# A change to a kernel

A Trainium2 kernel in raw Bass. Each change is traced through the code before it is run; then its result is given, and at the end why.

## The inputs

From the reference program:

~~~python
D_MODEL = 1024
BATCH = 1
SEQ = 512
DEPTH = 1
DEC_BATCH = 8
DEC_SEQ = 4
PAST_LEN = 1024
PAGE_SIZE = 128
EPS = 1e-6
SSD_HEAD_DIM = 64
SSD_INNER = D_MODEL
SSD_HEADS = SSD_INNER // SSD_HEAD_DIM
SSD_GROUPS = 4
SSD_HPG = SSD_HEADS // SSD_GROUPS
SSD_STATE = 128
SSD_CONV = 4
SSD_CHUNK = 128
SSD_CONV_DIM = SSD_INNER + 2 * SSD_GROUPS * SSD_STATE
ATT_HEADS = 8
ATT_HEAD_DIM = 128
ATT_KV_HEADS = 2
ATT_GROUP = ATT_HEADS // ATT_KV_HEADS
IDX_HEADS = 8
IDX_DIM = 64
TOPK_MAX = 256
Q_BLOCK = 128
N_BUCKETS = 32
MAX_DISTANCE = 128
SC_WIDTH = D_MODEL
SC_KERNEL = 3
N_EXPERT_GROUPS = 4
EXPERTS_PER_GROUP = 8
N_EXPERTS = N_EXPERT_GROUPS * EXPERTS_PER_GROUP
EXPERT_FF = 256
TOP_K_EXPERTS = 2
N_IN = sum(IN_SIZES)
kernel_name = "hybrid_ssd_dsa_shortconv_hmoe_step"
F32 = jnp.float32
~~~

The reference program's inputs, by name, type and shape:

~~~text
x_prompt: float32 [1, 512, 1024]
x_sample: float32 [8, 4, 1024]
c_prompt: float32 [1, 1024]
c_sample: float32 [8, 1024]
cache_k: float32 [1, 80, 128, 2, 128]
cache_v: float32 [1, 80, 128, 2, 128]
cache_kidx: float32 [1, 80, 128, 64]
state_ssm: float32 [1, 8, 16, 64, 128]
state_ssm_conv: float32 [1, 8, 3, 2048]
state_sc_conv: float32 [1, 8, 2, 1024]
page_table: int32 [8, 8]
ada_w: float32 [1, 1024, 6144]
ada_b: float32 [1, 6144]
norm1_w: float32 [1, 1024]
norm2_w: float32 [1, 1024]
w_in: float32 [1, 1024, 11352]
ssm_conv_w: float32 [1, 4, 2048]
ssm_conv_b: float32 [1, 2048]
ssm_dt_bias: float32 [1, 16]
ssm_a_log: float32 [1, 16]
ssm_d: float32 [1, 16]
ssm_norm_w: float32 [1, 1024]
sc_conv_w: float32 [1, 3, 1024]
rel_bias: float32 [32, 8]
w_out_ssm: float32 [1, 1024, 1024]
w_out_att: float32 [1, 1024, 1024]
w_out_sc: float32 [1, 1024, 1024]
w_o: float32 [1, 1024, 1024]
router_group_w: float32 [1, 1024, 4]
router_expert_w: float32 [1, 1024, 32]
exp_w_gate: float32 [1, 32, 1024, 256]
exp_w_up: float32 [1, 32, 1024, 256]
exp_w_down: float32 [1, 32, 256, 1024]
final_norm_w: float32 [1024]
~~~

## The kernel

This version passes the check below. Parts that the changes do not touch are left out, as marked.

~~~python
from collections import defaultdict
from contextlib import ExitStack
import numpy as np
import concourse.bass as bass
from concourse import mybir
F32 = mybir.dt.float32
I32 = mybir.dt.int32
U32 = mybir.dt.uint32
ACT = mybir.ActivationFunctionType
ALU = mybir.AluOpType
AX = mybir.AxisListType.X
P = 128
D = 1024
DC = D // P
SEQ = 512
QT = SEQ // P
NB, NS = 8, 4
NEW = NB * NS
NT = SEQ + NEW
HALF = NT // 2
NSEQ = 1 + NB
# ... lines 22 to 26 left out
H_ATT, DH, KV = 8, 128, 2
# ... lines 28 to 33 left out
K_SSD, K_SC = 4, 3
# ... lines 35 to 40 left out
NP = NE // 2
# ... lines 42 to 127 left out
        self.eng, self.sem, self.counts = eng, sem, counts
# ... lines 129 to 135 left out
    def at(self, start, *dims, parts=P, base=0):
        n = int(np.prod(dims))
        assert start + n <= self.size, (start, dims, self.size)
        v = self.t[base:base + parts, start:start + n]
        if len(dims) == 2:
            v = v.rearrange("p (a b) -> p a b", b=dims[1])
        if len(dims) == 3:
            v = v.rearrange("p (a b c) -> p a b c", b=dims[1], c=dims[2])
        return v
def build(nc, ins, outs):
    ctx = ExitStack()
    with ctx:
        in_use = []
        def sem(name):
            in_use.append(nc.alloc_semaphore(name=name))
            return in_use[-1]
# ... lines 152 to 159 left out
        A = Arena(ctx.enter_context(nc.sbuf_tensor("arena", [P, size], F32)), size)
# ... lines 161 to 168 left out
        def param(name, parts=P):
            at, w = PARAM_AT[name]
            return A.at(a_param + at, w, parts=parts)
        mods = A.at(take(48 * NSEQ), 48, NSEQ)
# ... lines 173 to 183 left out
        xT = A.at(a_x, DC, NT)
# ... lines 185 to 205 left out
        psum = ctx.enter_context(nc.psum_tensor("psum", [P, 8, 512], F32))
        pair = [psum[:, 2 * i:2 * i + 2, 0:HALF] for i in range(4)]
        QUARTERS = tuple((NEW * j, NEW) for j in range(4))
        QUARTER = NT // 4
# ... lines 210 to 283 left out
        def weight_sum(dve, n, sums, k, link, order=(0, 1)):
# ... lines 285 to 370 left out
        with nc.Block() as block:
            @block.sync
            def _(sp):
                first_params, first_consts = PARAM_AT["norm2"][0], CONST_AT["upto"][0]
                sp.dma_start(A.at(a_param, first_params), ins["params"][:, 0:first_params]).then_inc(s_par, 16)
                for n in range(4):
                    load_tile(sp, n)
                sp.dma_start(A.at(a_const, first_consts), ins["consts"][:, 0:first_consts]).then_inc(s_in, 16)
                for n in range(4, RING):
                    load_tile(sp, n)
                sp.dma_start(xT, ins["x"]).then_inc(s_x, 16)
                load_tiles(sp, RING, T_KI + 3)
                sp.dma_start(A.at(a_const + first_consts, CONST_W - first_consts),
                             ins["consts"][:, first_consts:CONST_W]).then_inc(s_in, 16)
                sp.dma_start(A.at(a_param + first_params, PARAM_W - first_params),
                             ins["params"][:, first_params:PARAM_W]).then_inc(s_in, 16)
                load_tiles(sp, T_KI + 3, T_KI + RING)
            @block.scalar
            def _(act):
# ... lines 390 to 392 left out
                def rows_out(g):
                    act.wait_ge(w_used, 4 * g + 4)
                    act.activation(mrow1[:, g * 512:g * 512 + 512], psum[:, ROWS_BANK[g], :],
                                   ACT.Copy).then_inc(s_mrow1, 1)
# ... lines 397 to 401 left out
                for c in range(DC):
                    act.activation(sqT[:, c, :], xT[:, c, :], ACT.Square).then_inc(s_sq, 1)
                act.wait_ge(s_ss, 1)
                act.activation(rstd, psum[:, 0, 0:QUARTER], ACT.Sqrt, bias=eps_col[:, 0:1],
                               scale=1.0 / D).then_inc(s_std, 1)
                rows_out(2)
                for c in range(DC):
# ... lines 409 to 412 left out
                    act.activation(hT[:, c, 0:SEQ], sqT[:, c, 0:SEQ], ACT.Identity,
                                   bias=mods[:, c, 0:1], scale=gain[:, 0, c, 0:1]).then_inc(s_h, 1)
            @block.tensor
            def _(pe):
                pe.wait_ge(s_csilu, 1)
                pe.wait_ge(s_pad, 1)
                def turn_rows(g):
                    pe.wait_ge(s_mrow1, g + 1)
                    for n in range(4 * g, 4 * g + 4):
                        mm = pe.matmul(psum[:, TURN_BANK[g], n * NSEQ:(n + 1) * NSEQ],
                                       lhsT=mrow1[:, n * P:n * P + P],
                                       rhs=const("stack")[:, 0:NSEQ], start=True, stop=True)
                    return mm
# ... lines 426 to 438 left out
                turn_rows(1).then_inc(s_modps, 1)
# ... lines 440 to 446 left out
                turn_rows(2).then_inc(s_modps, 1)
# ... lines 448 to 460 left out
                turn_rows(3).then_inc(s_modps, 1)
                first_tile(1, DC).then_inc(w_used, 1)
            @block.vector
            def _(dve):
                link = link_of(dve, v_link1)
                dve.memset(c_silu[:, :, NSEQ:32], 0.0).then_inc(s_pad, 1)
# ... lines 467 to 477 left out
                def x_normed(c):
                    dve.tensor_tensor(quarters(sqT[:, c, :]), quarters(xT[:, c, :]),
                                      psum[:, 0:4, 0:QUARTER], ALU.mult).then_inc(s_xn, 1)
# ... lines 481 to 504 left out
            def _(sp):
                sp.dma_start(page_tab[:], ins["page_table"]).then_inc(s_pt, 16)
                load_tiles(sp, T_KI + RING, T_Q)
                sp.wait_ge(s_ev2, 1)
                write(sp, outs["ki"], kiT[0:D_IDX, :])
                load_tiles(sp, T_Q, T_Z + RING)
                sp.wait_ge(s_took2, 7 * 3)
                write(sp, outs["k"], kT)
                sp.wait_ge(s_ev2, 4)
                write(sp, outs["v"][:, 0:4, :], v_tok[:, 0:4, :])
                write(sp, outs["v"][0:NEW, 4, :], v_tok[0:NEW, 4, :])
            @block.gpsimd
            def _(pool):
                pool.wait_ge(s_pt, 16)
                for a in range(2):
                  with pool.Fori(0, NB // 2) as b:
                    of_seq = [pool.value_load(page_tab[0:1, bass.ds(b * PAGES + (a * (NB // 2) * PAGES + j), 1)],
                                              min_val=0, max_val=POOL - 1) for j in range(PAGES)]
                    for j in range(PAGES):
                        pool.dma_start(
                            kidx[64 * a:64 * a + 64, bass.ds(b, 1), j * PAGE:(j + 1) * PAGE].rearrange(
                                "p a n -> p (a n)"),
                            ins["pages_i"][bass.ds(of_seq[j], 1)].rearrange("a p n -> (a p) n"),
                        ).then_inc(s_kidx, 16)
# ... lines 529 to 607 left out
            def _(act):
# ... lines 609 to 631 left out
                for k, (qt, h) in enumerate(IDX_UNITS):
# ... lines 633 to 636 left out
                    act.activation(rb[:, k % 2, 0:w], psum[:, 4 + k % 4, 0:w], ACT.Relu,
                                   scale=relu_scale).then_inc(s_relu, 1)
# ... lines 639 to 771 left out
            def _(sp):
                load_tiles(sp, T_Z + RING, T_SHORT + RING)
                sp.wait_ge(s_cgst, 8)
                write(sp, outs["sc_conv"], sc_state)
# ... lines 776 to 952 left out
            def _(act):
                def first_out(w):
# ... lines 955 to 958 left out
                    act.activation(parts_of(w)[0], bank3(w, 0), ACT.Copy).then_inc(s_first3, 1)
                def block_out(w):
                    act.wait_ge(s_prod3, 6 * w + 5)
                    row = rows_of(w)[0]
                    if w >= Z_FIRST:
                        if w == Z_FIRST + 2:
                            act.wait_ge(s_out, FIRST_OUTS)
                        act.activation(row[:, 0:HALF], bank3(w, 0), ACT.Copy).then_inc(s_first3, 1)
                    elif w < XB_FIRST:
# ... lines 968 to 972 left out
                        act.activation(row[:, 0:HALF], bank3(w, 0), ACT.Copy).then_inc(s_first3, 1)
                    else:
                        act.activation(row[:, 3:3 + HALF], bank3(w, 0), ACT.Copy).then_inc(s_first3, 1)
                def queries_spread():
                    act.wait_ge(s_qz0, 1)
                    for b in range(NB):
                        for kv in range(KV):
                            last = act.activation(
                                qz[:, kv, b, 16 * kv:16 * kv + 16].rearrange("p (g t) -> p g t", t=NS),
                                qT[:, GRP * kv:GRP * kv + GRP, SEQ + NS * b:SEQ + NS * b + NS], ACT.Copy,
                                scale=DH ** -0.5)
                    last.then_inc(s_qz, 1)
                def conv_first(j):
# ... lines 986 to 991 left out
                    act.activation(cacc[:, j % 2, :], xb[:, m, 0:LX], ACT.Identity,
                                   bias=param("conv_b")[:, m:m + 1],
                                   scale=param("conv_w").rearrange("p (m k) -> p m k", k=K_SSD)[:, m, 0:1]
# ... lines 995 to 999 left out
                for u in range(N_MAIN + 1):
# ... lines 1001 to 1003 left out
                    if u in (1, 2, 4):
# ... lines 1005 to 1009 left out
                        for a in range(2):
                            act.activation(rs[:, 2 * (kc % 2) + a, 0:w], psum[:, 4 + 2 * (kc > 0) + a, 0:w], ACT.Relu,
                                           scale=relu_scale).then_inc(s_srelu, 1)
                    k = u - A0
                    if 3 <= k < NU + 3:
                        qt, h = A_UNITS[k - 3]
                        act.wait_ge(s_pv, k - 2)
                        act.activation(qT[:, h, qt * P:qt * P + P], psum[:, 6, 0:P], ACT.Copy).then_inc(s_o, 1)
                    if 2 <= k < NU + 2:
# ... lines 1019 to 1022 left out
                        act.activation(pt4[:, 0:w], psum[:, 5, 0:w], ACT.Copy).then_inc(s_ptout, 1)
                    if u % 6 == 0 and u:
# ... lines 1025 to 1028 left out
                        act.activation(mrow, psum[:, 7, :], ACT.Copy).then_inc(s_mrow, 1)
                    if u % 2 == 0 and u < 2 * N_SEVEN:
                        first_out(u // 2)
                    if 1 <= k <= NU:
                        w = (A_UNITS[k - 1][0] + 1) * P
                        act.wait_ge(s_esum, k)
                        act.activation(sp4[:, (k - 1) % 3, 0:w], sp4[:, (k - 1) % 3, 0:w], ACT.Copy,
                                       scale=esum[:, k - 1:k]).then_inc(s_prob, 1)
# ... lines 1037 to 1261 left out
            def _(sp):
                sp.wait_ge(s_scd, 8)
                sp.wait_ge(w_used, pair_done(N_SEVEN - 2))
                pages_in(sp, 0)
                sp.wait_ge(s_out, outs_written[0])
            @block.gpsimd
            def _(pool):
                first = [page_numbers(pool, k, 0, 0) for k in range(2)]
                pool.wait_ge(s_scd, 8)
                for k in range(2):
                    pool.wait_ge(w_used, pair_done(N_SEVEN - 2 + k))
                    eight_pages(pool, k, 0, 0, first[k], s_kvs[k] if k else s_kv0)
                pages_in(pool, 1)
# ... lines 1275 to 1373 left out
            def _(act):
# ... lines 1375 to 1392 left out
                for a in range(2):
# ... lines 1394 to 1406 left out
                    else:
# ... lines 1408 to 1410 left out
                        act.activation(cs_rows, psum[:, 4, 0:P], ACT.Copy).then_inc(s_csout, 1)
# ... lines 1412 to 1417 left out
                    act.activation(ptn, psum[0:NEW, 6, 2 * P:3 * P], ACT.Copy).then_inc(s_stout, 1)
# ... lines 1419 to 1421 left out
                    act.activation(o5, psum[:, 6, 0:256], ACT.Copy).then_inc(s_o5, 1)
# ... lines 1423 to 1587 left out
        with nc.Block() as block:
# ... lines 1589 to 1644 left out
            def _(act):
# ... lines 1646 to 1652 left out
                for k, (i, g) in enumerate(C_UNITS):
# ... lines 1654 to 1666 left out
                    if g == 0:
                        act.wait_ge(s_t6b, i + 1)
                        act.activation(btok, psum[:, 0, :], ACT.Copy).then_inc(s_btok, 1)
# ... lines 1670 to 1679 left out
                for a in range(2):
                    act.activation(bm7[:, a, :], psum[:, 3, :], ACT.Copy,
                                   scale=const("quarter_seq")[:, a:a + 1]).then_inc(s_bm, 1)
# ... lines 1683 to 1954 left out
            def _(pool):
                pool.wait_ge(s_gp, 8)
                pool.wait_ge(s_new, NEW_CARRIED)
                pool.wait_ge(s_dec, 1)
                for a, gp in ROUNDS7:
                    for j in (2, 3):
                        st = part_of(a, gp, j).rearrange("p (h n) -> p h n", n=P_SSD)
                        pool.tensor_tensor(st, st, decays_of(a, gp, j), ALU.mult).then_inc(s_stdec, 1)
# ... lines 1963 to 2010 left out
            def _(sp):
                for b in range(NB):
                    sp.wait_ge(s_sud, 8 * (b // 4) + 4 + b % 4 + 1)
                    write(sp, outs["ssm_s"][:, b * D:(b + 1) * D], states[:, b, :])
            @block.sync
            def _(sp):
                sp.wait_ge(s_gy, 1)
                sp.dma_start(merged, short_dram.rearrange("m p n -> p m n")).then_inc(s_shin, 16)
                sp.wait_ge(s_out, outs_written[0])
                load_tiles(sp, T_MERGE + 2 * RING, T_END)
            @block.scalar
            def _(act):
                def sigmoid(e):
                    act.wait_ge(w_used, T_MERGE + 2 * (EARLY + e) + 2)
                    act.activation(halves(sg8[:, e % 2, :]), pairs_of(e)[1], ACT.Sigmoid).then_inc(s_sig, 1)
                act.wait_ge(s_b2ps, 1)
                act.activation(b2seq, psum[0:NSEQ, 2, 0:36], ACT.Copy).then_inc(s_b2seq, 1)
                act.wait_ge(s_ss8, 1)
                act.wait_ge(s_new, NEW_OFF)
                act.activation(rs8, psum[:, 0:2, 0:NT // 2], ACT.Sqrt, bias=eps_col[:, 0:1],
                               scale=1.0 / 256).then_inc(s_std8, 1)
                act.wait_ge(s_b2ps, 2)
                act.activation(b2[:, 0, :], psum[:, 3, 0:36], ACT.Copy)
                act.activation(b2[0:NEW, 1, :], psum[0:NEW, 3, 64:100], ACT.Copy).then_inc(s_b2, 1)
                for e in range(LATE):
                    sigmoid(e)
                for w in range(0, N_SEVEN, 2):
                    act.wait_ge(s_took, 7 * w + 7)
                    act.activation(sgw, sgw, ACT.Sigmoid).then_inc(s_sigw, 1)
            @block.tensor
            def _(pe):
# ... lines 2042 to 2046 left out
                def shift_logits():
                    pe.wait_ge(s_b2seq, 1)
                    pe.wait_ge(s_ad7, 2)
                    pe.matmul(psum[:, 3, 0:36], lhsT=const("ident", NSEQ)[:, 0:1].to_broadcast([NSEQ, P]), rhs=b2seq,
# ... lines 2051 to 2054 left out
                def group_sums():
                    for m in range(8):
                        g = m // 2
                        pe.wait_ge(s_sq8, m + 1)
                        for q in range(4):
                            mm = pe.matmul(psum[32 * q:32 * q + 32, g // 2, (g % 2) * QUARTER:(g % 2 + 1) * QUARTER],
                                           lhsT=const("ones")[:, 0:32], rhs=sq8[m][:, q * QUARTER:(q + 1) * QUARTER],
                                           start=(m % 2 == 0), stop=(m % 2 == 1))
                    mm.then_inc(s_ss8, 1)
                def spread_rstd(r):
# ... lines 2065 to 2069 left out
                    for q in range(4):
                        lo = 32 * q
                        mm = pe.matmul(psum[:, q, 0:2 * QUARTER],
# ... lines 2073 to 2122 left out
            def _(dve):
# ... lines 2124 to 2150 left out
                def normed(r):
                    dve.wait_ge(s_sp8, r + 1)
                    for m in range(4 * r, 4 * r + 4):
                        g = m // 2 % 2
                        dve.scalar_tensor_tensor(in_quarters(zT[:, m, :]), in_quarters(zT[:, m, :]),
                                                 param("ssm_norm")[:, m:m + 1],
                                                 psum[:, 0:4, g * QUARTER:(g + 1) * QUARTER],
# ... lines 2158 to 2198 left out
            def per_seq(cols):
                return cols[:, 1:NSEQ].unsqueeze(2).to_broadcast([P, NB, NS])
            (s_onehot, s_idx, s_gath, s_scat, s_rows, s_xps, s_xsb, s_gu, s_act, s_silu12, s_aps,
             s_asb) = (sem(n) for n in (
                "slot_onehot", "gather_index", "rows_gathered", "rows_scattered", "rows_cleared", "x_turned", "x_out", "gate_up", "act_ready", "silu_ready", "act_turned", "act_out"))
            s_tabi, s_rankdown = sem("table_index"), sem("ranks_lowered")
# ... lines 2205 to 2211 stand in the diff
            a_more = size - 2 * W_BLK
            blk = [A.at(at, W_BLK) for at in (
                *(a_q + W_BLK * i for i in range(4)), a_more, a_more + W_BLK, *(a_w + W_BLK * i for i in range(4)),
                a_ring + W_BLK, a_ring + 2 * W_BLK, a_ring, a_ring + 3 * W_BLK,
                a_w - 192 - 2 * W_BLK, a_w - 192 - W_BLK, a_h, a_h + W_BLK,
                a_w - 224 - 3 * W_BLK, a_w + 4 * W_BLK)]
# ... lines 2218 to 2249 left out
            xg_all = A.at(a_e, XG, D)
            xg = [xg_all[:, i, :] for i in range(XG)]
            xgT = A.at(a_e + 2048, DC * P)
            yst = A.at(a_e + 3072, D)
# ... lines 2254 to 2258 left out
            assert a_e + 7680 + 2 * NP == a_w - 192 - 2 * W_BLK and a_e + 5632 == a_w - 224 - 3 * W_BLK
            (s_sq11, s_ss11, s_std11, s_xs, s_xs7, s_xn, s_acc, s_hs11, s_rt, s_rl, s_ge, s_gi, s_pe2,
             s_pe2o) = (sem(n) for n in (
                "squares2", "square_sums2", "std2", "scaled_x", "scaled_x7", "scaled_new", "squares_added", "h2_sample",
                "router_logits", "router_logits_out", "group_exp", "group_args", "expert_exp", "expert_args"))
            s_row_ps, s_row_sb, s_rank, s_slot, s_tabps, s_tabw, s_round, s_pickw = (sem(n) for n in (
# ... lines 2265 to 2269 left out
            s_h2w = [sem(f"h2_written{i}") for i in range(3)]
            acc11 = A.at(a_e + 4 * NT, NT)
            sq11 = A.at(a_e + 5 * NT, 4, NT)
            assert a_e == a_free and a_free + 10 * NT <= a_xb and a_w + 8 * D == a_sums
            a_r11 = a_w + 8 * D
# ... lines 2275 to 2294 left out
            assert a_r11 == a_w + 4 * W_BLK and a_r11 + W_BLK <= a_r + 1520
# ... lines 2296 to 2309 left out
            assert 3 * P <= 2 * DC * NSEQ + DC * 32 and a_r + 2240 + 2 * NR * CAP <= a_more
# ... lines 2311 to 2318 left out
            def keep_busy(pe, bank, *widths):
                for n in widths:
                    pe.matmul(psum[:, bank, 0:n], lhsT=const("ident"), rhs=xT[:, 0, 0:n], start=True, stop=True)
            @block.sync
            def _(sp):
                sp.dma_start(xT, ins["x"]).then_inc(s_x10, 16)
# ... lines 2325 to 2358 left out
            def _(dve):
# ... lines 2360 to 2362 left out
                def residual(m, src):
                    gate, dst, new = mods[:, 16 + m, :], xT[:, m, 0:SEQ], xT[:, m, SEQ:NT]
                    dve.scalar_tensor_tensor(dst, src[:, 0:SEQ], gate[:, 0:1], dst, ALU.mult, ALU.add)
                    link(dve.tensor_tensor(by_seq(tmp), by_seq(src[:, SEQ:NT]), per_seq(gate), ALU.mult))
                    link(dve.tensor_tensor(new, new, tmp, ALU.add))
                    dve.sem_inc(s_res, 1)
                def scaled_new(a, b):
                    dve.tensor_tensor(new11[:, a:b].rearrange("p c (b t) -> p c b t", t=NS),
                                      xT[:, a:b, SEQ:NT].rearrange("p c (b t) -> p c b t", t=NS),
# ... lines 2372 to 2404 left out
            def _(act):
                act.activation(small[:, 0, 0:1], eps_col[:, 0:1], ACT.Sqrt)
                for c in range(DC):
# ... lines 2408 to 2410 left out
                    act.activation(sq11[:, c % 4, :], xT[:, c, :], ACT.Square).then_inc(s_sq11, 1)
                    if c < DC - 1:
                        act.activation(hT[:, c, 0:SEQ], xT[:, c, 0:SEQ], ACT.Identity,
                                       scale=gain[:, 1, c, 0:1]).then_inc(s_xs, 1)
                act.wait_ge(s_ss11, 1)
                for out, src in ((std11, psum[:, 1, 0:P]), (std_new, psum[:, 2, 0:NEW])):
                    act.activation(out, src, ACT.Sqrt, bias=eps_col[:, 0:1], scale=1.0 / D).then_inc(s_std11, 1)
                act.wait_ge(s_rl0, 1)
                act.activation(lgT[0:36, 0:256], psum[0:36, 0, 0:256], ACT.Copy).then_inc(s_lgt, 1)
                def rows_out(i):
                    m = P if i < 4 else NEW
                    act.wait_ge(s_row_ps, i + 1)
# ... lines 2423 to 2426 left out
                    if i < 4:
                        act.activation(out, src, ACT.Identity, scale=rcol[:, i:i + 1]).then_inc(s_row_sb, 1)
                    else:
                        act.activation(out, src, ACT.Copy).then_inc(s_row_sb, 1)
                    if i < 4 and i % 2:
                        act.wait_ge(s_row_sb, i + 1)
                        act.dma_start(h2_rows[(i - 1) * P:(i + 1) * P, :].rearrange("(i p) n -> p i n", p=P),
                                      rows11[:, i - 1:i + 1, :]).then_inc(s_h2w[i // 2], 16)
                    if i == 4:
                        act.wait_ge(s_row_sb, i + 1)
                        act.dma_start(h2_rows[SEQ:NT, :], row).then_inc(s_h2w[2], 16)
# ... lines 2438 to 2445 left out
            def _(pe):
# ... lines 2447 to 2476 left out
                def turn_rows(i):
                    m = P if i < 4 else NEW
                    if i >= 2:
                        pe.wait_ge(s_row_sb, i - 1)
                    if i == 4:
                        pe.wait_ge(s_hs11, 2)
                    b = 4 - 4 * (i % 2)
                    for c in range(DC):
                        mm = pe.transpose(psum[0:m, b + c // 4, (c % 4) * P:(c % 4) * P + P],
                                          hT[:, c, i * P:i * P + m], const("ident"))
                    mm.then_inc(s_row_ps, 1)
                for i in range(NR):
                    turn_rows(i)
# ... lines 2490 to 2551 left out
            def _(pool):
                for c in range(1, DC - 2):
                    pool.wait_ge(s_sq11, c + 1)
                    if c > 1:
                        pool.wait_ge(s_acc, c - 1)
                    pool.tensor_tensor(acc11, acc11 if c > 1 else sq11[:, 0, :], sq11[:, c % 4, :],
                                       ALU.add).then_inc(s_acc, 1)
                pool.wait_ge(s_res, DC)
                pool.wait_ge(s_sqsum, 1)
                pool.tensor_tensor(dshift, mods[:, 24:32, 1:NSEQ], mods[:, 24:32, 0:1].to_broadcast([P, DC, NB]),
                                   ALU.subtract).then_inc(p_link11, 1)
                pool.memset(xg_all, 0.0).then_inc(s_rows, 1)
                pool.wait_ge(s_rnew, 1)
                pool.wait_ge(s_rl0, 1)
                pool.tensor_tensor(new11, new11, std_new.unsqueeze(1).to_broadcast([P, DC, NEW]),
                                   ALU.mult).then_inc(s_hs11, 1)
                pool.wait_ge(s_hs11, 1)
                pool.wait_ge(p_link11, 1)
                by_token = new11.rearrange("p c (b t) -> p c b t", t=NS)
                pool.tensor_tensor(by_token, by_token, dshift.unsqueeze(3).to_broadcast([P, DC, NB, NS]),
                                   ALU.add).then_inc(s_hs11, 1)
            def last_pair(pe, half, a, b):
                for c in range(a, b):
                    pe.matmul(psum[:, 4 * half + c // 2, c % 2 * 256:c % 2 * 256 + 256],
                              lhsT=yst[:, c * P:c * P + P], rhs=slot_tok[:, 256 * half:256 * half + 256],
# ... lines 2577 to 2581 left out
            def _(sp):
# ... lines 2583 to 2598 left out
                with sp.Fori(0, trips) as r:
                    for at in range(BLOCKS):
                        if at == 0:
                            sp.wait_ge(s_room, 1)
                        if at == 6:
                            sp.wait_ge(s_room, 2)
                        if at in (10, 11):
                            sp.wait_ge(w_used, T_O + 2 * (at - 8))
# ... lines 2607 to 2614 stand in the diff
                        block_in(r, at)
            @block.gpsimd
            def _(pool):
                pool.sem_inc(s_round, 1)
                pool.sem_inc(s_xps, XG)
                last_token, last_row = pool.to_reg(NT - 1), pool.to_reg(2 * NT - 1)
                n_rounds = rounds(pool)
                for k in range(3):
                    pool.wait_ge(s_h2w[k], 16)
                with pool.Fori(0, n_rounds) as r:
                    pool.wait_ge(s_rows, 1)
                    for p in range(NP + LAG - 1):
                        k = p % XG
                        if p == LAG:
                            pool.wait_ge(s_yo, r * NP + 1)
                            pool.sem_inc(s_passed, 1)
                            pool.indirect_dma_start(
                                out=y_rows, out_offset=bass.IndirectOffsetOnAxis(tab_last, 0),
                                in_=yst, in_offset=None,
                                bounds_check=last_row, oob_is_err=False).then_inc(s_scat, 16)
                        if p < NP:
# ... lines 2636 to 2640 left out
                            pool.indirect_dma_start(
                                out=xg[k], out_offset=None, in_=h2_rows,
                                in_offset=bass.IndirectOffsetOnAxis(gat_i[:, p:p + 1], 0),
                                bounds_check=last_token, oob_is_err=False).then_inc(gath[k], 16)
                        if p >= LAG:
                            pool.wait_ge(s_yo, r * NP + (p - LAG + 2))
# ... lines 2647 to 2655 stand in the diff
            def _(pe):
                def turn_x(r, p):
                    pe.wait_ge(gath[p % XG], r * (16 * NP // XG) + (p // XG * 16 + 16))
                    pe.wait_ge(s_xsb, r * NP + (p + 1))
                    for c in range(DC):
                        mm = pe.transpose(psum[:, c // 4, (c % 4) * P:(c % 4) * P + P],
                                          xg[p % XG][:, c * P:c * P + P], const("ident"))
# ... lines 2663 to 2752 left out
            def _(act):
                with act.Fori(0, rounds(act)) as r:
                    for p in range(NP):
                        k = p % 2
                        act.wait_ge(s_gu, r * (4 * NP) + (4 * p + 4 + LEAD))
                        act.activation(sil[:, k, :], psum[:, 2 + k, 0:FF], ACT.Silu).then_inc(s_silu12, 1)
                        act.wait_ge(s_aps, r * NP + (p + 1))
                        act.activation(actT[:, k, :], psum[:, 6, 0:2 * P], ACT.Copy).then_inc(s_asb, 1)
            @block.vector
            def _(dve):
                def mix(r, p):
                    k = p % 2
                    dve.wait_ge(s_silu12, r * NP + (p + 1))
                    dve.tensor_tensor(actb[:, k, :], sil[:, k, :], psum[:, 2 + k, FF:2 * FF],
# ... lines 2767 to 2780 stand in the diff
                                          ALU.mult).then_inc(out, 1)
                def one_hot_slots():
                    for k in range(2):
# ... lines 2784 to 2786 left out
                def x_out(r, p):
                    dve.wait_ge(s_xps, r * NP + (p + XG + 1))
                    dve.tensor_tensor(xgT.rearrange("p (c n) -> p c n", n=P),
                                      psum[:, 0:2, :].rearrange("p a (c n) -> p (a c) n", n=P),
                                      mods[:, 24:32, 0:1].to_broadcast([P, DC, P]), ALU.add).then_inc(s_xsb, 1)
# ... lines 2792 to 2844 left out
                with dve.Fori(0, rounds(dve)) as r:
# ... lines 2846 to 2866 left out
                    last_y_out(r)
                    dve.wait_ge(s_round, r + 2)
                    places(r + 2)
# ... lines 2870 to 2884 stand in the diff
                lo, n, _ = PART[h]
                return ap[:, lo:lo + 4 * n].rearrange("p (q n) -> p q n", q=4)
            def turned(c, i):
# ... lines 2888 to 2892 left out
            def _(sp):
                sp.wait_ge(s_scattered, 1)
                for i in LOADED:
                    m = P if i < 4 else NEW
                    sp.dma_start(yr[0:m, i, :], y_rows[2 * i * P:2 * i * P + 2 * m, :].rearrange(
# ... lines 2898 to 2905 stand in the diff
            def _(pe):
                def part_sums(h, c):
# ... lines 2908 to 2914 stand in the diff
                    if c == DC - 1:
                        mm.then_inc(s_pe13, 1)
                def part_spread(h):
                    _, n, at = PART[h]
# ... lines 2919 to 2923 left out
                    mm.then_inc(s_pe13, 1)
                def last_pair_new():
                    for c in range(DC):
# ... lines 2927 to 2933 stand in the diff
                                       start=False, stop=(i % 2 == 1 or i == 4), is_transpose=True,
                                       skip_group_check=True)
                        if i == 3 and c % 2:
                            mm.then_inc(s_pe13, 1)
# ... lines 2938 to 2962 stand in the diff
                    act.activation(rq13[:, at:at + n], psum[:, SUMS[h], 0:n], ACT.Sqrt, bias=eps_col[:, 0:1],
                                   scale=1.0 / D).then_inc(s_std13, 1)
# ... lines 2965 to 2978 stand in the diff
                def rows_added(i):
                    m = P if i < 4 else NEW
                    dve.wait_ge(s_yrs[i], 16)
                    a, b = yr[0:m, i, 0:D], yr[0:m, i, D:2 * D]
# ... lines 2983 to 3024 stand in the diff
              w_o, router_group_w, router_expert_w, exp_w_gate, exp_w_up, exp_w_down, final_norm_w):
    f = lambda a: np.asarray(a)
    def cols(v):
# ... lines 3028 to 3059 left out
    part = {
        "ada_b": cols(f(ada_b)[0]), "norm1": cols(f(norm1_w)[0]), "norm2": cols(f(norm2_w)[0]),
        "final": cols(final_norm_w),
# ... lines 3063 to 3115 left out
~~~

## The check

Each version is built for the chip and then run in the instruction-level simulator with its race detector on. The run must end, and the outputs must be finite and agree with the reference within bounds. A version can fail by a data race, a semaphore race, a deadlock, NaN or inf, wrong values, a read of memory that it has not written, or a refusal by the build. The simulator fills memory that was never written with NaN and refuses most reads of bytes that still belong to an earlier tile. The race detector takes semaphore waits and drains, with what follows from them, as order. Queue order serves between TensorE's matmuls and transposes, except in the row-tile case below; on another engine it does not order a compute instruction's write after an earlier compute instruction's read, whatever the distance. It also counts as data races, when nothing orders them, two engines on one PSUM bank and 32-partition quadrant, reads included; two matmuls from different row tiles of one tiling mode into one bank and quadrant; and two Pool instructions in which different Q7 cores both read or both write the same 16 partitions, the cores being counted from each operand's start partition. A wait on an engine's compute instruction covers its earlier compute instructions. Most reads of SBUF or PSUM bytes last written under another tensor's name are refused, padding included.

## Change 1, to the kernel above

~~~diff
--- before.py
+++ after.py
@@ -2205,7 +2205,7 @@
             s_wtab, v_link12 = sem("weights_out"), v_link6
             s_dn, s_yo, s_gath1, s_scat1, s_passed = (sem(n) for n in (
                 "down_ready", "y_staged", "rows_gathered1", "rows_scattered1", "dma_may_start"))
-            XG, LAG = 2, 3
+            XG, LAG, SCATS = 2, 3, 16 * (NP - 1)
             gath = (s_gath, s_gath1)
             a_w = a_xb + DC * NT + 2 * D
             W_BLK = 2 * D
@@ -2607,8 +2607,9 @@
                         if at == 12:
                             sp.wait_ge(w_used, T_END)
                         if at == 16:
-                            for k in range(3):
-                                sp.wait_ge(s_h2w[k], 16)
+                            sp.wait_ge(s_row_ps, NR)
+                        if at == 17:
+                            sp.wait_ge(gath[0], 16)
                         if at == 19:
                             sp.wait_ge(s_pickw, 1)
                             sp.reg_load(trips, all_counted)
@@ -2647,9 +2648,11 @@
                             pool.sem_inc(s_passed, 1)
                             pool.indirect_dma_start(
                                 out=y_rows, out_offset=bass.IndirectOffsetOnAxis(tab_i[:, p - LAG:p - LAG + 1], 0),
-                                in_=yst, in_offset=None,
-                                bounds_check=last_row, oob_is_err=False).then_inc(s_scat, 16)
-                    pool.wait_ge(s_scat, r * (16 * NP) + 16 * NP)
+                                in_=xg[0] if p - LAG == NP - 2 else yst, in_offset=None,
+                                bounds_check=last_row, oob_is_err=False).then_inc(
+                                    s_scat1 if p - LAG == NP - 2 else s_scat, 16)
+                    pool.wait_ge(s_scat, r * SCATS + SCATS)
+                    pool.wait_ge(s_scat1, r * 16 + 16)
                     pool.sem_inc(s_round, 1)
                 pool.sem_inc(s_scattered, 1)
             @block.tensor
@@ -2767,14 +2770,16 @@
                                       ALU.mult).then_inc(s_act, 1)
                 def y_out(r, p):
                     dve.wait_ge(s_dn, r * (2 * NP) + (2 * p + 2 + LEAD))
-                    dve.wait_ge(s_scat, r * (16 * NP) + (p + 1) * 16)
+                    if p < NP - 2:
+                        dve.wait_ge(s_scat, r * SCATS + (p + 1) * 16)
+                    out = yst if p < NP - 2 else xg[0]
                     if p == 1:
                         dve.tensor_copy(tab_last, tab_i[:, NP - 1:NP])
-                    dve.tensor_scalar(yst.rearrange("p (a n) -> p a n", n=512), psum[:, 4:6, :],
+                    dve.tensor_scalar(out.rearrange("p (a n) -> p a n", n=512), psum[:, 4:6, :],
                                       wtab[:, p:p + 1], None, ALU.mult).then_inc(s_yo, 1)
                 def last_y_out(r):
                     p = NP - 1
-                    dve.wait_ge(s_scat, r * (16 * NP) + 16 * NP)
+                    dve.wait_ge(s_scat, r * SCATS + SCATS)
                     for h, out in ((0, s_yhalf), (1, s_yo)):
                         dve.wait_ge(s_dn, r * (2 * NP) + (2 * p + 1 + h + LEAD))
                         dve.tensor_scalar(yst[:, 512 * h:512 * h + 512], psum[:, 4 + h, :], wtab[:, p:p + 1], None,
@@ -2870,15 +2875,21 @@
                     weights(r + 2)
             s_yc, s_pe13, s_yres, s_sq13, s_std13, s_y13, s_r13 = (sem(n) for n in (
                 "y_rows_added", "tail_products_done", "y_residual", "squares3", "std3", "y_ready", "rstd3_ready"))
+            s_pool13, s_y13p = sem("pool_steps_of_tail"), sem("y_ready_of_pool")
+            YRES = {(0, c): c + 1 + (c >= 2) for c in range(DC)} | {(1, c): DC + 2 + c for c in range(DC)}
+            NEW_GATED = 3
             PE13_SUMS, PE13_SPREAD = (7, 9), (8, 10)
+            POOLS = (range(0, 4), range(6, DC))
+            STORED = ((0, 4, 2, 6), (0, 6, 2, 4))
             v_link13 = v_link6
             s_yrs = [sem(f"y_rows_loaded{i}") for i in range(NR)]
             yr = A.at(a_q, NR, 2 * D)
             sq13 = A.at(a_w, DC, NT)
             rq13 = A.at(a_w + DC * NT, QUARTER)
             tmp13 = A.at(a_w + DC * NT + QUARTER, DC, NEW)
-            LOADED = (0, 4, 1, 2, 3)
-            ADDED = (0, 4, 1, 2, 3)
+            rs13 = A.at(a_w + DC * NT + QUARTER + DC * NEW, 544)
+            LOADED = (0, 1, 4, 2, 3)
+            ADDED = (0, 1, 4, 2)
             PART = ((0, 64, 0), (256, 72, 64))
             SUMS = (1, 4)
             def part_quarters(ap, h):
@@ -2898,8 +2909,12 @@
                         "(p w) n -> p (w n)", w=2)).then_inc(s_yrs[i], 16)
                 for h in range(2):
                     lo, hi = PART[h][0], PART[h][0] + 4 * PART[h][1]
-                    for c in range(0, DC, 2):
-                        sp.wait_ge(s_y13, DC * h + c + 2)
+                    for c in STORED[h]:
+                        if c in POOLS[h]:
+                            sp.wait_ge(s_y13p, len(POOLS[0]) * h + POOLS[h].index(c) + 2)
+                        else:
+                            mine = [k for k in range(DC) if k not in POOLS[h]]
+                            sp.wait_ge(s_y13, (DC - len(POOLS[0])) * h + mine.index(c) + 2)
                         write(sp, outs["y"][:, c:c + 2, lo:hi], sq13[:, c:c + 2, lo:hi])
                 sp.wait_ge(s_out, outs_written[0])
             @block.tensor
@@ -2908,7 +2923,7 @@
                     lo, n, at = PART[h]
                     pe.wait_ge(s_sq13, DC * h + c + 1)
                     if c == 0:
-                        pe.wait_ge(s_yres, DC + 1 + 2 if h else 1 + 4)
+                        pe.wait_ge(s_yres, YRES[h, 1 + 2 * (1 - h)])
                     for q in range(4):
                         mm = pe.matmul(psum[32 * q:32 * q + 32, SUMS[h], 0:n], lhsT=const("ones")[:, 0:32],
                                        rhs=sq13[:, c, lo + q * n:lo + q * n + n], start=(c == 0), stop=(c == DC - 1))
@@ -2927,7 +2942,10 @@
                         pe.matmul(turned(c, 4), lhsT=yst[:, c * P:c * P + P], rhs=slot_tok[:, SEQ:NT],
                                   start=(c == 0), stop=False, skip_group_check=True)
                 def turn_rows(i):
-                    pe.wait_ge(s_yc, 1 + ADDED.index(i))
+                    if i == 3:
+                        pe.wait_ge(s_pool13, 1)
+                    else:
+                        pe.wait_ge(s_yc, 1 + ADDED.index(i))
                     m = P if i < 4 else NEW
                     for c in range(DC):
                         mm = pe.matmul(turned(c, i), lhsT=yr[0:m, i, c * P:c * P + P], rhs=const("ident", m)[:, 0:m],
@@ -2938,25 +2956,39 @@
                     if i in (1, 4):
                         mm.then_inc(s_pe13, 1)
                 last_pair(pe, 0, 4, DC)
+                turn_rows(0)
                 last_pair_new()
-                turn_rows(0)
+                turn_rows(1)
                 turn_rows(4)
-                turn_rows(1)
                 last_pair(pe, 1, 0, 4)
                 last_pair(pe, 1, 6, DC)
-                pe.wait_ge(s_yres, 1)
+                pe.wait_ge(s_yres, NEW_GATED)
                 last_pair(pe, 1, 4, 6)
                 turn_rows(2)
                 turn_rows(3)
                 for c in range(DC):
                     part_sums(0, c)
                 for c in range(DC):
-                    if c == 4:
+                    if c == 2:
                         part_spread(0)
                     part_sums(1, c)
                 part_spread(1)
+            xs13 = A.at(a_w + DC * NT + QUARTER + DC * NEW + NT, 4 * 256 + 2 * 288)
+            def scaled_x(h, c):
+                at, n = POOLS[h].index(c), 4 * PART[h][1]
+                return xs13[:, 1024 * h + n * at:1024 * h + n * at + n]
+            def spread_of(h):
+                lo, n, _ = PART[h]
+                return rs13[:, lo:lo + 4 * n].rearrange("p (q n) -> p q n", q=4)
             @block.scalar
             def _(act):
+                def scaled(h, chunks):
+                    for c in chunks:
+                        act.activation(scaled_x(h, c), xT[:, c, PART[h][0]:PART[h][0] + 4 * PART[h][1]], ACT.Identity,
+                                       scale=param("final")[:, c:c + 1])
+                def spread_out(h):
+                    act.wait_ge(s_pe13, PE13_SPREAD[h])
+                    act.activation(spread_of(h), psum[:, 4 * h:4 * h + 4, 0:PART[h][1]], ACT.Copy).then_inc(s_std13, 1)
                 def root(h):
                     _, n, at = PART[h]
                     act.wait_ge(s_pe13, PE13_SUMS[h])
@@ -2965,14 +2997,20 @@
                 act.wait_ge(s_scattered, 1)
                 act.activation(rq13[:, 0:1], eps_col[:, 0:1], ACT.Sqrt)
                 for c in range(DC):
-                    act.wait_ge(s_yres, 1 + c + 1)
+                    act.wait_ge(s_yres, YRES[0, c])
                     act.activation(sq13[:, c, 0:256], xT[:, c, 0:256], ACT.Square).then_inc(s_sq13, 1)
+                scaled(0, POOLS[0][:3])
+                root(0)
+                scaled(0, POOLS[0][3:])
+                act.wait_ge(s_pool13, 2)
                 for c in range(DC):
-                    if c == 2:
-                        root(0)
-                    act.wait_ge(s_yres, DC + 1 + c + 1)
+                    if c == 4:
+                        spread_out(0)
+                    act.wait_ge(s_yres, YRES[1, c])
                     act.activation(sq13[:, c, 256:NT], xT[:, c, 256:NT], ACT.Square).then_inc(s_sq13, 1)
                 root(1)
+                scaled(1, POOLS[1])
+                spread_out(1)
             @block.vector
             def _(dve):
                 link = link_of(dve, v_link13)
@@ -2983,42 +3021,53 @@
                     dve.tensor_tensor(a, a, b, ALU.add).then_inc(s_yc, 1)
                 def residual(half, a, b):
                     for c in range(a, b):
-                        dve.wait_ge(s_pe13, 2 if half == 0 else 3 + c // 2)
+                        dve.wait_ge(s_pe13, 1 if half == 0 else 3 + c // 2)
                         dst = xT[:, c, 256 * half:256 * half + 256]
                         src = psum[:, 4 * half + c // 2, c % 2 * 256:c % 2 * 256 + 256]
                         dve.scalar_tensor_tensor(dst, src, mods[:, 40 + c, 0:1], dst, ALU.mult,
                                                  ALU.add).then_inc(s_yres, 1)
                 def inverse(h):
                     _, n, at = PART[h]
-                    dve.wait_ge(s_std13, h + 1)
+                    dve.wait_ge(s_std13, 2 * h + 1)
                     dve.reciprocal(rq13[:, at:at + n], rq13[:, at:at + n]).then_inc(s_r13, 1)
                 def final(h, a, b):
-                    _, n, at = PART[h]
-                    dve.wait_ge(s_pe13, PE13_SPREAD[h])
+                    dve.wait_ge(s_std13, 2 * h + 2)
                     for c in range(a, b):
-                        dve.scalar_tensor_tensor(part_quarters(sq13[:, c, :], h), part_quarters(xT[:, c, :], h),
-                                                 param("final")[:, c:c + 1], psum[:, 4 * h:4 * h + 4, 0:n],
-                                                 ALU.mult, ALU.mult).then_inc(s_y13, 1)
+                        if c not in POOLS[h]:
+                            dve.scalar_tensor_tensor(part_quarters(sq13[:, c, :], h), part_quarters(xT[:, c, :], h),
+                                                     param("final")[:, c:c + 1], psum[:, 4 * h:4 * h + 4, 0:PART[h][1]],
+                                                     ALU.mult, ALU.mult).then_inc(s_y13, 1)
                 rows_added(0)
+                rows_added(1)
                 rows_added(4)
-                rows_added(1)
-                dve.wait_ge(s_pe13, 1)
+                residual(0, 0, 2)
+                rows_added(2)
+                dve.wait_ge(s_pe13, 2)
                 by_token = lambda a: a.rearrange("p c (b t) -> p c b t", t=NS)
-                link(dve.tensor_tensor(
+                dve.tensor_tensor(
                     by_token(tmp13), psum[:, 6, 0:DC * NEW].rearrange("p (c b t) -> p c b t", b=NB, t=NS),
-                    mods[:, 40:48, 1:NSEQ].unsqueeze(3).to_broadcast([P, DC, NB, NS]), ALU.mult))
-                dve.tensor_tensor(xT[:, :, SEQ:NT], xT[:, :, SEQ:NT], tmp13, ALU.add).then_inc(s_yres, 1)
-                rows_added(2)
-                residual(0, 0, 3)
-                rows_added(3)
-                residual(0, 3, DC)
-                residual(1, 0, 5)
+                    mods[:, 40:48, 1:NSEQ].unsqueeze(3).to_broadcast([P, DC, NB, NS]), ALU.mult).then_inc(s_yres, 1)
+                residual(0, 2, DC)
+                residual(1, 0, 4)
                 inverse(0)
-                residual(1, 5, DC)
-                final(0, 0, 5)
+                residual(1, 4, DC)
+                final(0, 4, 6)
                 inverse(1)
-                final(0, 5, DC)
+                final(0, 6, DC)
                 final(1, 0, DC)
+            @block.gpsimd
+            def _(pool):
+                pool.wait_ge(s_yrs[3], 16)
+                a, b = yr[:, 3, 0:D], yr[:, 3, D:2 * D]
+                pool.tensor_tensor(a, a, b, ALU.add).then_inc(s_pool13, 1)
+                pool.wait_ge(s_yres, NEW_GATED)
+                pool.tensor_tensor(xT[:, :, SEQ:NT], xT[:, :, SEQ:NT], tmp13, ALU.add).then_inc(s_pool13, 1)
+                for h in range(2):
+                    pool.wait_ge(s_std13, 2 * h + 2)
+                    for c in POOLS[h]:
+                        pool.tensor_tensor(part_quarters(sq13[:, c, :], h),
+                                           scaled_x(h, c).rearrange("p (q n) -> p q n", q=4), spread_of(h),
+                                           ALU.mult).then_inc(s_y13p, 1)
 def inputs_of(x_prompt, x_sample, c_prompt, c_sample, cache_k, cache_v, cache_kidx, state_ssm, state_ssm_conv,
               state_sc_conv, page_table, ada_w, ada_b, norm1_w, norm2_w, w_in, ssm_conv_w, ssm_conv_b,
               ssm_dt_bias, ssm_a_log, ssm_d, ssm_norm_w, sc_conv_w, rel_bias, w_out_ssm, w_out_att, w_out_sc,
~~~

### Trace

1. Hunks in order.
- `SCATS = 16 * (NP - 1)` is a new constant.
- Weight loads: blocks `at == 16` (`a_h`) and `at == 17` (`a_h + W_BLK`) change their waits.
- Pool scatters: pair NP-2 now leaves from `xg[0]` on `s_scat1`; the round-end waits change.
- DVE `y_out` and `last_y_out`: new counts, and pair NP-2 writes `xg[0]`.
- Tail constants: `YRES`, `NEW_GATED`, `POOLS`, `STORED`, buffer `rs13`, new `LOADED`/`ADDED`.
- SP stores: new order, waiting on `s_y13` or `s_y13p`.
- PE: new row order, `part_spread(0)` at c == 2, `s_pool13` for row tile 3.
- ACT: `scaled`, `spread_out`, buffer `xs13`.
- DVE: new order, the `tmp13` add and part of `final` leave it.
- GpSimd: a new tail block.

2. Block 16. The removed waits were `s_h2w[k]` for three k. `s_row_ps` reaches NR = 5 after the fifth `turn_rows`, whose transposes read `hT[:, c, ...]`. An increment on a PE transpose covers PE's earlier reads. Block 16 covers columns 0–2047 of the 4352 of `hT`, and rows going out to DRAM come from `rows11`, which ACT fills from PSUM while `hT` is still being read. Its address is left out, but it cannot share live `hT` bytes.

3. Block 17 and later. Could `gath[0] >= 16` lose the removed order? Pool issues the first gather only after `pool.wait_ge(s_h2w[k], 16)` for all three, so that wait implies the old ones. Could it hang? Gather p = 0 depends on routing, not on blocks 17–19; the pre-increment `pool.sem_inc(s_xps, XG)` supplies a count for the first buffers. Block 19 already waited for `s_pickw`. Could two gathers fill the 16 jointly? Gather p = 2 reuses `xg[0]`, and `turn_x(r, 0)` waits for the first full 16; the reuse guard itself is in left-out lines 2636–2640, unchanged.

4. Scatter counts with NP = 16, LAG = 3. `p` runs 0..17. At p = 3 the `tab_last` scatter goes out, then p-3 = 0..14. Of these 16, number 14 moves to `s_scat1`, leaving 15 on `s_scat` = SCATS/16. `y_out(r, 0)` waits r·240+16, `y_out(r, 13)` waits r·240+224 (tab_last and 0..12), `last_y_out` waits r·240+240 (0..13). All yst readers are finished before yst is rewritten. `s_yo` still gains 16 a round, and p = 17 waits r·16+16, which is `y_out(14)` given the one initial count that p = LAG implies.

5. `xg[0]` as output staging. Pair 14 is even, so its gathered rows were in `xg[0]`. PE read them in `turn_x(14)`; DVE waited `s_xps` for `x_out(14)` and then `s_dn` for that pair, so the overwrite follows the read. The next gather into `xg[0]` is in the next round, after `pool.wait_ge(s_scat1, r * 16 + 16)`. Rows skipped there by the bounds check keep finite values. `s_round`, which releases `places(r + 2)`, also follows both waits, so `tab_i` is safe.

6. Can scatters 13 and 14 overlap? Yes: `y_out(14)` no longer waits for scatter 13, and both write `y_rows`. The bound `2 * NT - 1` and the tail's read of `2 * m` rows as pairs indicate one row per token and choice, so valid destinations are disjoint. Neither accumulates. Separate semaphores keep partial increments from mixing. A detector judging an indirect write by the whole tensor would object; nothing printed says that it does, so this stays a residual risk.

7. `s_pe13` in the new order. `turn_rows(1)` gives 1, `turn_rows(4)` gives 2, `turn_rows(3)` gives 3..6, sums(0) 7, spread(0) 8, sums(1) 9, spread(1) 10. These match `PE13_SUMS` and `PE13_SPREAD`. `residual(0, ...)` waits 1, which covers rows 0 and 1 and the earlier `last_pair(pe, 0, ...)`. `tmp13` waits 2. `residual(1, c)` waits 3 + c//2. `s_yc` is 1, 2, 3, 4 for rows 0, 1, 4, 2, as `ADDED` states.

8. `s_yres`: residual(0) c = 0, 1 give 1, 2; `tmp13` gives 3; c = 2..7 give 4..9; half 1 gives 10..17. `YRES[0, 2]` = 4, `YRES[0, 7]` = 9, `YRES[1, 0]` = 10, so all agree. Sums bank 1 holds c = 2, 3 and waits `YRES[0, 3]` = 5; sums bank 4 holds half-1 c = 0, 1 and waits `YRES[1, 1]` = 11. Bank 6 is reused by `last_pair(pe, 1, 4, 6)` only after 3, when DVE has read the new-token sums.

9. Is there a cycle? ACT squares half 0, then root(0) needs sums(0), which need those squares. Half-1 squares need `s_pool13` 2, which needs `s_yres` 3. ACT stops at c == 4 for `s_pe13` 8: PE needs squares 9 and 10 and inverse(0). DVE reaches inverse(0) after residual(1, 0..3), needing only `s_pe13` 4. Squares 4–7 need residual(1, 4..7), which follow inverse(0). inverse(1) needs root(1), which needs `s_pe13` 9, and DVE is only behind final(0, 4, 6), released by std 2. No cycle.

10. PSUM sharing. `spread_out(0)` reads banks 0–3 on ACT; DVE's `final(0)` waits `s_std13` 2, after it. Meanwhile residual(1, 4..7) is in banks 6–7 and sums(1) in bank 4. Spread(1) rewrites 4–7 only once inverse(1) has followed all of residual(1); `final(1)` waits 4, after ACT's read. `s_std13` runs root 1, spread 2, root 3, spread 4, so `2 * h + 1` and `2 * h + 2` fit.

11. New bytes. From `a_w`: `sq13` 4352, `rq13` 136, `tmp13` 256, `rs13` 544, then `xs13` at 5288 with 1600 columns, ending at 6888. That is inside the four weight blocks, 8192 columns. Pair 15's weight reads precede `last_pair` on PE, and ACT writes here only after `s_yres`. `scaled_x(0, 3)` ends at 1024; `scaled_x(1, 7)` ends at 1600. Pool's reads of these follow a `spread_out` increment, which covers ACT's earlier `scaled` writes.

12. Pool tail. Operands are all SBUF, which GpSimd needs since the Trainium skill's PSUM page denies it PSUM. Row tile 3 is added by Pool only, after `s_yrs[3]`; PE waits `s_pool13` 1. `tmp13` is read after `s_yres` 3, replacing the link. ACT's wait for 2 orders half-1 reads of new columns, and DVE's `final(1)` inherits it through std 4. Pool's overwrite of `sq13` half 0 follows `s_pe13` 8 through std 2; ACT writes other columns then.

13. Stores. Half 0: pool c = 0, 2 wait 2, 4; DVE c = 4, 6 wait 2, 4. Half 1: pool c = 6 waits 6; DVE c = 0, 2, 4 wait 6, 8, 10. The totals are 6 and 10, exactly what is produced.

14. No printed line yields a fault. The riskiest new access is the overlapping scatter pair into `y_rows`, closed by distinct table rows and the round-end waits on `s_scat` and `s_scat1`; next is `xg[0]`, closed by the `s_scat1` wait. Left-out buffer addresses are a smaller doubt. A pass is the forecast, with an unordered access as the alternative.

Verdict before the run: it passes the check (chance of passing: 77 in 100).

### Result

The version passed the check. It also gave the right result on a Trainium2 chip.

## Why change 1 passed

A near version deadlocked:

~~~text
DeadlockException: Deadlock detected!
simulate(): machine quiescent with 68 timeline(s) still parked — deadlock:
  core 0 I-12772: parked on SemWait { wait: SyncWait { sync_type: semaphore, id: 249, ant_name: Some("y_ready_of_pool"), wait_mode: sem_ge_imm, wait_value: Some(2), wait_reg: None }, receive_overhead_ns: 0 }
  core 0 I-12909: parked on SemWait { wait: SyncWait { sync_type: semaphore, id: 244, ant_name: Some("squares3"), wait_mode: sem_ge_imm, wait_value: Some(11), wait_reg: None }, receive_overhead_ns: 29 }
[cut]
~~~

From that version to this one (the hunks that bear on the fault; 3 others are left out):

~~~diff
--- before.py
+++ after.py
@@ -2966,5 +2970,5 @@
                     part_sums(0, c)
                 for c in range(DC):
-                    if c == 3:
+                    if c == 2:
                         part_spread(0)
                     part_sums(1, c)
@@ -3001,5 +3005,5 @@
                 act.wait_ge(s_pool13, 2)
                 for c in range(DC):
-                    if c == 2:
+                    if c == 4:
                         spread_out(0)
                     act.wait_ge(s_yres, YRES[1, c])
~~~

The tail could most easily have broken in the loop between ACT and PE around the half-0 spread. In half 1 ACT stops at `if c == 4: spread_out(0)`, waiting for `PE13_SPREAD[0]` = 8, with 8 + 4 = 12 increments of `s_sq13` already given. PE reaches `part_spread(0)` at `if c == 2:`, after `part_sums(1, 0)` and `part_sums(1, 1)`, which need counts 9 and 10. Ten is within twelve, so PE can spread and release ACT.

The near version had `c == 3` on PE and `c == 2` on ACT. ACT stopped with 10 squares given. PE first had to run `part_sums(1, 2)`, which waits for `DC * 1 + 2 + 1` = 11. The message shows that wait, "squares3" at 11. ACT's own wait does not stand in the printed part; it follows from the code. "y_ready_of_pool" at 2 is a victim: SP's first store waits for Pool, and Pool waits for `s_std13` 2 from `spread_out(0)`.

The rule comes from the code: PE's wait before the spread must not exceed what ACT has given before it stops. By these counts either edit alone breaks the cycle (neither alone was run). The near version on a chip: not run.

The trace in hindsight. Step 9 decided it: squares 9 and 10 before the spread, ACT stopping only at c == 4. That is the cycle the near version closed.

False: step 11, "ACT writes here only after `s_yres`", for the range it counts from `a_w`. ACT writes `rq13[:, 0:1]` after only `act.wait_ge(s_scattered, 1)`; that line is unchanged. For `xs13` and `rs13` the words hold.

Among the steps resting on left-out lines: 2 (the addresses of `hT`, `rows11` and `row`, the last sent for i == 4), 3 (the guard on buffer reuse), 5 (the calling order), 6 (the table's contents) and 10 (part of `part_spread`).

The simulator run settles step 6's doubt for the checker: the overlapping scatters into `y_rows` were not reported.

To carry over. When a spread or other shared step moves inside loops on two engines, compare the count the producer has given before it stops with the count the consumer needs before it releases it.
